# A change to a kernel

A Trainium2 kernel in Tile. Each change is traced through the code before it is run; then its result is given, and at the end why.

## The inputs

From the reference program:

~~~python
D_MODEL = 1024
BATCH = 1
SEQ = 256
DEPTH = 2
N_A = DEPTH // 2
N_B = DEPTH - N_A
CONV_WIDTH = 31
N_HEADS = 8
HEAD_DIM = 64
V_DIM = 2 * HEAD_DIM
QK_WIDTH = 2 * N_HEADS * HEAD_DIM
V_WIDTH = N_HEADS * V_DIM
N_BUCKETS = 32
MAX_DISTANCE = 128
Q_BLOCK = 128
N_EXPERTS = 16
N_GROUPS = 4
EXPERTS_PER_GROUP = N_EXPERTS // N_GROUPS
TOP_K = 2
D_EXPERT = 512
ALPHA = (2.0 * DEPTH) ** 0.25
BETA = (8.0 * DEPTH) ** -0.25
LN_EPS = 1e-5
DEPTH_2 = 1
N_META = 16
SSD_HEAD_DIM = 64
SSD_INNER = D_MODEL
SSD_HEADS = SSD_INNER // SSD_HEAD_DIM
SSD_GROUPS = 2
SSD_STATE = 128
SSD_CONV = 4
CHUNK = 128
SB_HEAD_DIM = 64
SB_WIDTH = D_MODEL
SB_HEADS = SB_WIDTH // SB_HEAD_DIM
MIX_WIDTH = SSD_INNER + SB_WIDTH
D_FF = 256 * ((8 * D_MODEL // 3 + 255) // 256)
FFN_CONV = 3
EPS = 1e-6
XBC_WIDTH = SSD_INNER + 2 * SSD_GROUPS * SSD_STATE
OFF_Z = 0
OFF_XBC = OFF_Z + SSD_INNER
OFF_DT = OFF_XBC + XBC_WIDTH
OFF_Q = OFF_DT + SSD_HEADS
OFF_K = OFF_Q + SB_WIDTH
OFF_V = OFF_K + SB_WIDTH
def setup_inputs(seed=0):
    out = dict(first_inputs(seed))
    for name, value in second_inputs(seed + 1).items():
        if name != "x":
            out[name + "_2"] = value
    return out
def setup_inputs(seed=0):
    import zlib
    import numpy as np
    out = dict(_drawn_inputs(seed))
    spreads = {}
    factors = {'b_subln_g': 2.852, 'ssd_conv_b_2': 6.832, 'ffn_conv_b_2': 8.0}
    for name, (base, spread) in spreads.items():
        noise = np.random.default_rng([zlib.crc32(name.encode()), seed]).standard_normal(out[name].shape)
        drawn = base * np.exp(spread * noise) if base else spread * noise
        out[name] = __import__('jax').numpy.asarray(drawn.astype(out[name].dtype))
    for name, factor in factors.items():
        out[name] = (out[name] * factor).astype(out[name].dtype)
    return out
~~~

## The kernel

This version passes the check below. Parts that the changes do not touch are left out, as marked.

~~~python
import math
from contextlib import ExitStack
import ml_dtypes
import numpy as np
import concourse.bass as bass
import concourse.tile as tile
from concourse import mybir
F32 = mybir.dt.float32
FR = mybir.dt.float32r
BF16 = mybir.dt.bfloat16
I32 = mybir.dt.int32
AF = mybir.ActivationFunctionType
ALU = mybir.AluOpType
AX = mybir.AxisListType
P = 128
D = 1024
KT = D // P
T = 256
TB = T // P
DEPTH = 2
CW = 31
NH = 8
N_BUCKETS = 32
MAX_DISTANCE = 128
NE = 16
NG = 4
EG = 4
DE = 512
CAP = 64
ALPHA = (2.0 * DEPTH) ** 0.25
LN_EPS = 1e-5
LAMBDA_INIT = 0.8 - 0.6 * math.exp(-0.3 * 1)
NMETA = 16
L = NMETA + T
SH = 16
EPS = 1e-6
DFF = 2816
FT = DFF // P
XT = 12
# ... lines 40 to 46 stand in the diff
POOL_LO = (4, 11)
DIAGS = 5
LO_DVE = 4
LO_BOTH = 4
XH_ACT = (1, 2, 3)
LAGS = (6, 2, 2)
M0 = NMETA - 2
NM = L - M0
COLS = {
    "a": [("b_pw1", 16), ("w_dw", KT * CW), ("b_dw", KT), ("a_g", KT), ("a_b", KT)],
    "m": [("subln_g", 1), ("mix_g0", KT), ("mix_b0", KT), ("ffn_g0", KT), ("ffn_b0", KT), ("mix_g1", KT), ("mix_b1", KT),
          ("router_w", KT * NE), ("groups", NE)],
    "e": [("fin_g", KT), ("fin_b", KT), ("mix_pre", KT), ("cw", XT * 4), ("cb", XT), ("ssd_g", KT), ("sb_g", KT), ("mix_post", KT),
          ("ffn_pre", KT), ("fw", FT * 3), ("fb", FT), ("ssd_d", KT), ("w_dt", KT * 16)],
}
COL_AT = {}
for _g, _c in COLS.items():
    _n = 0
    for _name, _w in _c:
        COL_AT[_name] = (_g, _n)
        _n += _w
ROWS = [("b_pw2", D), ("mix_g0", D), ("mix_b0", D), ("ffn_g0", D), ("ffn_b0", D), ("mix_g1", D), ("mix_b1", D),
        ("ffn_post", D), ("router_b", NE), ("dt_bias", 16), ("a_log", 16), ("lam", 256)]
# ... lines 70 to 75 left out
def shape_constants():
# ... lines 77 to 80 left out
    return {
        "m": {"ident": np.eye(P), "iota": np.broadcast_to(1 + np.arange(CAP), (P, CAP)), "tie": np.broadcast_to(tie.reshape(1, 16), (P, 16))},
# ... lines 83 to 113 left out
def pack(I):
# ... lines 115 to 143 left out
    c["router_w"] = g["router_w"].reshape(KT, P, NE).transpose(1, 0, 2).reshape(P, -1)
    c["groups"] = (np.arange(P)[:, None] % 32 == np.arange(NE)[None, :]).astype(np.float32)
# ... lines 146 to 173 left out
    for l in range(DEPTH):
        us = []
        for p in range(NE // 2):
# ... lines 177 to 197 left out
class Net:
    LAG = LAGS[0]
    def __init__(self, tc, I, out, dbg=None):
        self.tc = tc
        self.nc = tc.nc
        self.I = I
# ... lines 204 to 207 left out
        self.live = []
# ... lines 209 to 213 left out
        self.held = {}
# ... lines 215 to 220 left out
        self.held[name] = pool.tile(list(src.shape), BF16 if name[-1] == "b" else F32, name=name)
        dma(self.held[name], src)
    def col(self, name, j=0, n=1):
        g, at = COL_AT[name]
        return self.held[f"cols_{g}"][:, at + j:at + j + n]
    def cst(self, name):
        g, at, n = CST_AT[name]
        return self.held[f"cst_{g}"][:, at:at + n]
    def row(self, name, pool, tag, late=False):
        at, n = ROW_AT[name]
# ... lines 231 to 236 left out
    def bank(self, name):
        return self.ps.tile([P, 512], F32, tag="ps", name=name)
    def pool(self, ctx, name, bufs, side="right", **k):
        return ctx.enter_context(self.tc.tile_pool(name=name, bufs=bufs, side=side, reuse_waits="tile", **k))
    def order(self, phases):
        plan = []
        add = lambda nm, *ix: plan.extend((nm, i, s) for i in ix for s in range(2))
# ... lines 244 to 266 left out
        t = self.rings[ring].tile([P, 1024], F32, tag="unit", name=f"u_{nm}_{i}_{s}")
# ... lines 268 to 274 left out
        self.rings[ring] = self.pool(ctx, ring, n, side="left")
        last = min(self.issued + n, len(self.plan))
        while self.issued < last:
            self.issue(ring)
    def flush(self, lag=0):
        while len(self.used) > lag:
            r = self.used.pop(0)
            if r in self.rings and self.issued < len(self.plan) and self.retire.get(r, self.plan[self.issued][0]) == self.plan[self.issued][0]:
                self.issue(r)
    def half(self, nm, i, s):
        if not self.live:
            self.flush()
        a, b, c, t, ring = self.live.pop(0)
        assert (a, b, c) == (nm, i, s), (a, b, c, nm, i, s)
        self.used.append(ring)
        self.flush(self.LAG)
        return t
    def unit(self, nm, i):
        return [self.half(nm, i, s) for s in range(2)]
# ... lines 294 to 301 stand in the diff
    def preload(self, table):
        a = self.nc.scalar
        i = a.preload_act_table_set(table) if isinstance(table, str) else a.preload_act_table(table)
        self.tc.keep_in_program_order(i)
    def warm(self, n):
        pw = self.bank("warm")
        for _ in range(n):
            m = self.nc.tensor.matmul(pw, self.warm_b, self.warm_b[:, 0:1].to_broadcast([P, 512]), start=True, stop=True)
            self.tc.keep_in_program_order(m)
    def split_half(self, w, s, lo=None, pin=None):
        nc = self.nc
        w = w[s]
        h = self.wsp.tile([P, 1024], FR, tag="wh", name="wh")
        l = self.wsp.tile([P, 1024], FR, tag="wl", name="wl")
        c = nc.scalar.activation(h, w, AF.Copy)
        if pin:
            self.after(c, pin)
        self.n_half += 1
        eng = lo or (nc.gpsimd if self.n_half % 2 else nc.vector)
        if lo == "both":
            for eng, c in ((nc.vector, slice(0, 512)), (nc.gpsimd, slice(512, 1024))):
# ... lines 323 to 326 left out
    def mm3(self, ps, lh, ll, rh, rl, first, last):
        mm = self.nc.tensor.matmul
        mm(ps, lh, rh, start=first, stop=False)
        mm(ps, lh, rl, start=False, stop=False)
        mm(ps, ll, rh, start=False, stop=last)
# ... lines 332 to 366 left out
    def normalize(self, src, dst, name, table=None):
        nc = self.nc
        mv = self.tiny.tile([P, TB, 2], F32, tag="bnmv", name=f"mv_{name}")
        for tb in range(TB):
            st = self.tiny.tile([P, 2, 6], F32, tag="bnst", name=f"st_{name}{tb}")
            for i in range(2):
                nc.vector.bn_stats(st[:, i], src[tb][i])
            nc.vector.bn_aggr(mv[:, tb], st)
# ... lines 375 to 381 left out
        for tb in range(TB):
            c = slice(tb, tb + 1)
# ... lines 384 to 387 left out
    def to_fm(self, src, evac, name):
        nc = self.nc
        for i in range(KT // 2):
            bank = self.bank(f"fm_{name}{i}").rearrange("p (j t) -> p j t", j=2)
            for tb in range(TB):
                for j in range(2):
                    nc.tensor.transpose(bank[:, j, tb * P:(tb + 1) * P], src[tb][:, (2 * i + j) * P:(2 * i + j + 1) * P], self.ident)
# ... lines 395 to 399 left out
    def build(self, phases="ABCDE"):
        tc, nc = self.tc, self.nc
        self.order(phases)
        with ExitStack() as ctx:
# ... lines 404 to 407 left out
            self.ps = left("ps", 8, space=bass.MemoryType.PSUM)
# ... lines 409 to 457 left out
    def inject(self, name):
        xs = [self.act.tile([P, D], F32, tag=f"xacc{tb}", name=f"inj_{name}{tb}") for tb in range(TB)]
        for tb in range(TB):
# ... lines 461 to 465 left out
    def first_loads(self, between=lambda: None):
# ... lines 467 to 475 left out
        self.ident = self.cst("ident")
        self.rbias = self.row("router_b", self.const, "router_b")
    def rel_bias(self, pool):
# ... lines 479 to 488 left out
        nc.scalar.dma_start(self.vecd, vec.unsqueeze(1).to_broadcast([NH, P, 384]))
# ... lines 490 to 497 left out
    def phase_a(self, late, early, c3):
# ... lines 499 to 502 left out
        xh = a.tile([P, KT, T], FR, tag="ah", name="xh")
        xl = a.tile([P, KT, T], FR, tag="al", name="xl")
# ... lines 505 to 510 left out
        for q in range(4):
            s = slice(2 * q, 2 * q + 2)
# ... lines 513 to 520 left out
        wc = lambda j, k: self.col("w_dw", j * CW + k)
        NPE = len(CONV_PE)
        hph = e1.tile([P, NPE, PADW + T], FR, name="hph")
        hpl = e1.tile([P, NPE, PADW + T], FR, name="hpl")
        wch = e1.tile([P, NPE * CW], FR, name="wch")
        wcl = e1.tile([P, NPE * CW], F32, name="wcl")
        taps = self.col("w_dw", CONV_PE[0] * CW, NPE * CW)
        nc.gpsimd.tensor_copy(wch, taps)
        nc.gpsimd.tensor_tensor(wcl, taps, wch.bitcast(F32), ALU.subtract)
        def diags():
            n = 0
            for i in range(NPE):
                for k in range(0, CW, TAPS):
                    t = e4.tile([P, 2, TAPS, P], FR, tag="dg", name=f"dg{i}_{k}")
                    at, m = i * CW + k, min(TAPS, CW - k)
                    for s, w in enumerate((wch.bitcast(F32), wcl)):
                        if n < DIAGS or n % 2:
                            for q in range(m):
                                d = nc.scalar.activation(t[:, s, q], self.ident, AF.Copy, scale=w[:, at + q:at + q + 1])
                                if n == 0 and s == 0 and q == 0:
                                    self.tc.keep_in_program_order(d)
                        else:
                            nc.gpsimd.tensor_tensor(t[:, s, :m], self.ident.unsqueeze(1).to_broadcast([P, m, P]),
                                                    w[:, at:at + m].unsqueeze(2).to_broadcast([P, m, P]), ALU.mult)
# ... lines 545 to 550 left out
        def conv(js):
            for j in js:
                acc = accs[:, j % 2 * T:(j % 2 + 1) * T]
                nc.vector.tensor_scalar(acc, hp[:, j, 0:T], wc(j, 0), self.col("b_dw", j), op0=ALU.mult, op1=ALU.add)
# ... lines 555 to 557 left out
        res = [self.act.tile([P, D], F32, tag=f"xacc{tb}", name=f"res{tb}") for tb in range(TB)]
        n = [self.act.tile([P, D], F32, tag=f"x{tb}", name=f"n{tb}") for tb in range(TB)]
        for j in range(KT):
# ... lines 561 to 572 left out
            sg = e2.tile([P, T], F32, tag="sg", name=f"sg{j}")
            nc.scalar.activation(sg, pb[:, 0], AF.Sigmoid, bias=self.col("b_pw1", KT + j))
            nc.vector.scalar_tensor_tensor(hp[:, j, PADW:], pb[:, 1], self.col("b_pw1", j), sg, op0=ALU.add, op1=ALU.mult)
# ... lines 576 to 579 left out
        for tb in range(TB):
            self.load(res[tb], self.I["x"][tb * P:(tb + 1) * P])
        for i, j in enumerate(CONV_PE):
            pc = self.bank(f"cv{j}")[:, :T]
            for c in range(0, CW, TAPS):
                t = dg.pop(0) if dg else next(dgs)
                for k in range(c, min(c + TAPS, CW)):
                    s = slice(k, k + T)
                    self.mm3(pc, t[:, 0, k - c], t[:, 1, k - c], hph[:, i, s], hpl[:, i, s], k == 0, k == CW - 1)
            nc.scalar.activation(y[:, j], pc, AF.Identity, bias=self.col("b_dw", j))
# ... lines 590 to 595 left out
        for tb in range(TB):
            halves.append([self.bank(f"ty{tb}{h}") for h in range(2)])
            for j in range(KT):
                nc.tensor.transpose(halves[tb][j // 4][:, j % 4 * P:(j % 4 + 1) * P], y[:, j, tb * P:(tb + 1) * P], self.ident)
# ... lines 600 to 604 left out
        sh = a.tile([P, KT, T], FR, tag="ah", name="sh")
        sl = a.tile([P, KT, T], FR, tag="al", name="sl")
        def evac(j, pt):
            s = a2.tile([P, T], F32, tag="sil", name=f"sil{j}")
            nc.scalar.activation(s, pt, AF.Silu, bias=self.col("a_b", j), scale=self.col("a_g", j))
# ... lines 610 to 612 left out
        for tb in range(TB):
# ... lines 614 to 621 left out
        self.open_ring(c3, "ring4", RING4)
        return res
    def proj_q(self, nm, units, ah, al, done, pp=None, lo=None):
        pp = pp or [[self.bank(f"{nm}_{tb}{nh}") for nh in range(2)] for tb in range(TB)]
        k0 = 0
        for u in units:
            w = self.unit(nm, u)
            hl = {}
            steps = [(kk, tb, nh) for kk in range(2) for tb in range(TB) for nh in range(2)]
            if u == KT // 2 - 1:
                steps.sort(key=lambda x: x[1:])
            for kk, tb, nh in steps:
                if kk not in hl:
                    hl[kk] = self.split_half(w, kk, lo=lo if not k0 else None)
                    k0 += 1
                wh, wl = hl[kk]
                k = 2 * u + kk
                s = slice(nh * 512, nh * 512 + 512)
                t = slice(tb * P, tb * P + P)
                self.mm3(pp[tb][nh], ah[:, k, t], al[:, k, t], wh[:, s], wl[:, s], k == 0, k == KT - 1)
                if k == KT - 1:
                    done(tb, nh, pp[tb][nh])
        return pp
    def mix_rows(self, l, late=True):
        return [self.row(f"mix_{c}{l}", self.yy, t, late) for c, t in (("g", "yh"), ("b", "yl"))]
    def moe(self, l, n, gname, bname, last_rings, rows):
        nc = self.nc
        with ExitStack() as ctx:
            b1 = self.pool(ctx, f"mb1_{l}", 1)
            b2 = self.pool(ctx, f"mb2_{l}", 2)
            self.LAG = LAGS[1]
            self.retire = {r: f"moe{l}" for r in last_rings}
            xacc = n
            xnh, xnl = [], []
            for tb in range(TB):
                xnh.append(self.act.tile([P, D], FR, tag=f"x{tb}", name=f"nh_{l}{tb}"))
# ... lines 658 to 667 stand in the diff
                    nc.scalar.activation(d, pt, AF.Identity, bias=self.col(bname, j), scale=self.col(gname, j))
            self.to_fm(n, evac, f"x1T{l}")
# ... lines 670 to 676 stand in the diff
            for tb in range(TB):
                nc.tensor.matmul(pa[:, tb * NE:(tb + 1) * NE], lgs[:, tb * P:(tb + 1) * P], self.col("groups", 0, NE), start=True, stop=True)
            aff = b1.tile([P, TB, NE], F32, name=f"affs{l}")
            nc.scalar.activation(aff, pa[:, :TB * NE].rearrange("p (t e) -> p t e", t=TB), AF.Sigmoid)
# ... lines 681 to 710 stand in the diff
                return xe
# ... lines 712 to 723 stand in the diff
            def col2(ps, a, b, ra, rb, first, last):
                nc.tensor.matmul(ps[0:64], a, ra, start=first, stop=last)
                self.upped = nc.tensor.matmul(ps[64:128], b, rb, start=first, stop=last)
            def two_halves(i, s, k):
                return [self.half(f"moe{l}", i + e, s).rearrange("p (k n) -> p k n", k=k) for e in range(2)]
            def up(p, q, xe, name):
                ps = self.bank(f"{name}{l}{p}")
                for h in range(2):
                    for s in range(2):
# ... lines 733 to 739 stand in the diff
                for tb in tbs:
                    for nh in range(2):
                        pc = last[tb][nh] if last else self.bank(f"pc{l}{p}{tb}{nh}")
                        s = slice(nh * 512, nh * 512 + 512)
                        pin(nc.tensor.matmul(pc, sT[:, tb], yh[:, s], start=not last, stop=False))
                        pin(nc.tensor.matmul(pc, sT[:, tb], yl[:, s], start=False, stop=not last or p == 7))
                        if not last:
                            nc.vector.tensor_tensor(xacc[tb][:, s], pc, xacc[tb][:, s], ALU.add)
            identr = b1.tile([P, P], FR, name=f"identr{l}")
            nc.vector.tensor_copy(identr, self.ident)
            st = select(0)
            identr = b1.tile([P, P], FR, name=f"identr{l}")
            nc.vector.tensor_copy(identr, self.ident)
            self.preload(AF.Silu)
            xe = gather(0, st)
            for tb in range(TB):
                self.after(nc.vector.scalar_tensor_tensor(xacc[tb], n[tb], ALPHA, g_row, op0=ALU.mult, op1=ALU.mult), self.taken)
                nc.vector.scalar_tensor_tensor(xacc[tb], b_row, ALPHA, xacc[tb], op0=ALU.mult, op1=ALU.add)
            prev = sums = None
            def split(tb, high, low, eng):
                xh, xl = [self.act.tile([P, D], FR, tag=t, name=f"x{c}_{l}{tb}") for c, t in (("h", high), ("l", low))]
                nc.scalar.activation(xh, xacc[tb], AF.Copy)
                eng.tensor_tensor(xl, xacc[tb], xh.bitcast(F32), ALU.subtract)
                return xh, xl
            def residual(tb, xh, xl):
                for nh in range(2):
                    s = slice(nh * 512, (nh + 1) * 512)
                    nc.tensor.matmul(sums[tb][nh], identr, xh[:, s], start=True, stop=False)
                    nc.tensor.matmul(sums[tb][nh], identr, xl[:, s], start=False, stop=False)
            for p in range(8):
                if p == 7:
                    parts = split(0, "x0", "x1", nc.gpsimd)
                pg = up(p, 0, xe, "pg")
                if p == 7:
                    sums = [[self.bank(f"sum{l}{tb}{nh}") for nh in range(2)] for tb in range(TB)]
                    residual(0, *parts)
# ... lines 776 to 781 stand in the diff
                h = b1.tile([P, DE], F32, tag="h", name=f"h{l}{p}")
                nc.scalar.activation(h, pg, AF.Silu)
                if p == 7:
# ... lines 785 to 797 stand in the diff
                    nc.tensor.transpose(pt[:, k], h[:, k * P:(k + 1) * P], self.ident)
                hT = b1.tile([P, 4, P], F32, tag="h", name=f"hT{l}{p}")
# ... lines 800 to 806 stand in the diff
                        wa, wb = two_halves(12 * p + 8 + 2 * hh, kk, 1)
                        k = 2 * hh + kk
                        for nh in range(2):
                            s = slice(nh * 512, nh * 512 + 512)
                            col2(py[nh], hT[:, k, 0:64], hT[:, k, 64:128], wa[:, 0, s], wb[:, 0, s], k == 0, k == 3)
                yh = self.yy.tile([P, D], FR, tag="yh", name=f"yh{l}{p}")
                yl = self.yy.tile([P, D], FR, tag="yl", name=f"yl{l}{p}")
                for nh in range(2):
                    s = slice(nh * 512, nh * 512 + 512)
                    nc.scalar.activation(yh[:, s], py[nh], AF.Copy, scale=gc)
                    nc.vector.scalar_tensor_tensor(yl[:, s], py[nh], gc, yh[:, s].bitcast(F32), op0=ALU.mult, op1=ALU.subtract)
                prev = (yh, yl, sT, p)
            combine(*prev, sums)
            if f"y{2 * l + 1}0" in self.dbg:
                for tb in range(TB):
                    t = self.act.tile([P, D], F32, tag=f"xacc{tb}", name=f"d_{l}{tb}")
                    for nh in range(2):
                        nc.vector.tensor_copy(t[:, nh * 512:(nh + 1) * 512], sums[tb][nh])
                    self.dump(f"y{2 * l + 1}{tb}", t)
        self.LAG = LAGS[0]
        return [self.act.tile([P, D], F32, tag=f"xacc{tb}", name=f"y_{l}{tb}") for tb in range(TB)], sums
    def rank(self, pool, v, n, name):
        nc = self.nc
        g = v.shape[1]
        vi = v.unsqueeze(2).to_broadcast([P, g, n, n])
        vj = v.unsqueeze(3).to_broadcast([P, g, n, n])
        tie = self.cst("tie").rearrange("p (j i) -> p j i", j=4)[:, :n, :n].unsqueeze(1).to_broadcast([P, g, n, n])
# ... lines 834 to 837 left out
        nc.vector.tensor_reduce(rk, d, AX.X, ALU.add)
        return rk
    def route(self, l, b1, aff):
        nc = self.nc
        t1 = lambda name, shape, dt=F32, tag=None: b1.tile(shape, dt, tag=tag or name, name=f"{name}{l}")
        sel = t1("sel", [P, TB * NG, EG])
        nc.vector.tensor_tensor(sel.rearrange("p (t g) e -> p t (g e)", t=TB), aff, self.rbias.unsqueeze(1).to_broadcast([P, TB, NE]), ALU.add)
        rk = self.rank(b1, sel, EG, f"e{l}")
        top = t1("top", [P, TB * NG, EG])
        nc.vector.scalar_tensor_tensor(sel, rk, 1.5, sel, op0=ALU.is_lt, op1=ALU.mult)
        gs = t1("gs", [P, TB, NG])
        nc.vector.tensor_reduce(gs.rearrange("p t g -> p (t g)"), sel, AX.X, ALU.add)
        nc.vector.tensor_scalar(top, rk, 1.5, None, op0=ALU.is_lt)
        rg = self.rank(b1, gs, NG, f"g{l}")
        mask = t1("mask", [P, TB, NE], tag="sel")
        maskb = t1("maskb", [P, TB, NE], BF16)
        for m in (maskb, mask):
            nc.vector.scalar_tensor_tensor(m.rearrange("p t (g e) -> p (t g) e", g=NG), rg.rearrange("p t g -> p (t g)").unsqueeze(2).to_broadcast([P, TB * NG, EG]),
                                           0.5, top, op0=ALU.is_lt, op1=ALU.mult)
        pp = self.bank(f"pos{l}")
        nc.tensor.matmul(pp[:, 0:16], self.cst("before"), maskb[:, 0], start=True, stop=True)
        nc.tensor.matmul(pp[:, 16:32], self.cst("ones_b"), maskb[:, 0], start=True, stop=False)
        nc.tensor.matmul(pp[:, 16:32], self.cst("before"), maskb[:, 1], start=False, stop=True)
        nc.tensor.matmul(pp[:, 32:48], self.cst("ones_b"), maskb[:, 0], start=True, stop=False)
        nc.tensor.matmul(pp[:, 32:48], self.cst("ones_b"), maskb[:, 1], start=False, stop=True)
        nmf = t1("nmf", [P, 1])
        nc.vector.tensor_reduce(nmf, pp[:, 32:48], AX.X, ALU.max)
        nmax = t1("nmax", [P, 1], I32)
        nc.vector.tensor_copy(nmax, nmf)
        posm = t1("posm", [P, TB, NE])
        nc.vector.scalar_tensor_tensor(posm, pp[:, 0:32].rearrange("p (t e) -> p t e", t=TB), 1.0, mask, op0=ALU.add, op1=ALU.mult)
# ... lines 869 to 885 stand in the diff
            w = self.yy.tile([P, D], F32, tag="yl", name="ovw")[:, :512]
            nc.sync.dma_start(w, units[bass.ds(p * 12 + i, 1), :, kk * 512:(kk + 1) * 512].rearrange("o p n -> p (o n)"))
# ... lines 888 to 894 stand in the diff
                    pt = self.bank("ovt").rearrange("p (k s) -> p k s", k=4)
                    for k in range(4):
                        j = 4 * h + k
                        c = slice(j * P, (j + 1) * P)
                        nc.tensor.matmul(pt[:, k], xnh[tb][:, c], identr, start=True, stop=False)
                        nc.tensor.matmul(pt[:, k], xnl[tb][:, c], identr, start=False, stop=True)
                        nc.vector.tensor_scalar(xT[:, j], pt[:, k], self.col(gname, j), self.col(bname, j), op0=ALU.mult, op1=ALU.add)
                with tc.For_i(0, NE // 2) as p:
                    for s in range(2):
                        pq = []
                        for q in range(2):
                            ps = self.bank(f"ov{q}")
                            for k in range(KT):
                                nc.tensor.matmul(ps, xT[:, k], chunk(p, 4 * q + 2 * (k // 4) + s, k % 4), start=k == 0, stop=k == KT - 1)
                            pq.append(ps)
                        hh = self.yy.tile([P, 2, DE], F32, tag="yh", name="ovh")
                        h, hT = hh[:, 0], hh[:, 1].rearrange("p (k s) -> p k s", k=4)
                        nc.scalar.activation(h, pq[0], AF.Silu)
                        nc.vector.tensor_tensor(h, h, pq[1], ALU.mult)
                        pt = self.bank("ovt").rearrange("p (k s) -> p k s", k=4)
                        for k in range(4):
                            nc.tensor.transpose(pt[:, k], h[:, k * P:(k + 1) * P], self.ident)
                        nc.vector.tensor_copy(hT, pt)
                        for nh in range(2):
                            ps = self.bank("ovy")
                            for k in range(4):
                                nc.tensor.matmul(ps, hT[:, k], chunk(p, 8 + 2 * (k // 2) + s, 2 * (k % 2) + nh), start=k == 0, stop=k == 3)
                            x = xacc[tb][:, nh * 512:(nh + 1) * 512]
                            nc.vector.scalar_tensor_tensor(x, ps, gov[:, tb, s:s + 1], x, op0=ALU.mult, op1=ALU.add)
                    sh = b1.tile([P, NE - 2], F32, tag="sel", name="ovsh")
                    nc.vector.tensor_copy(sh, gov[:, tb, 2:])
                    nc.vector.tensor_copy(gov[:, tb, :NE - 2], sh)
    def attention(self, n, c3):
# ... lines 928 to 938 left out
        top = ExitStack()
        ex = self.pool(top, "pcx", 1)
        xh = ex.tile([P, KT, T], FR, name="cxh")
        xl = ex.tile([P, KT, T], FR, name="cxl")
        def evac(j, pt):
            t = e4.tile([P, 384], F32, tag="e", name=f"xt{j}")[:, :T]
            self.moved = nc.scalar.activation(t, pt, AF.Identity, bias=self.col("ffn_b0", j), scale=self.col("ffn_g0", j))
# ... lines 946 to 956 left out
        xacc = n
        def dense(nm, u, done):
# ... lines 959 to 961 left out
            for s in range(2):
                if nm == "wq":
                    pb = {s: self.bank(f"{nm}{u}{s}")[:, :T]}
                wh, wl = [t.rearrange("p (k m) -> p k m", k=KT) for t in (ahead.pop(0) if ahead else self.split_half(w, s, *first.pop() if first else ()))]
# ... lines 966 to 969 left out
            if nm == "wk":
                done(slice(0, 2), pb)
        V = [e1.tile([P, D], F32, name=f"V{tb}") for tb in range(TB)]
        def values(nh):
            pp = [self.bank(f"wv{nh}{tb}") for tb in range(TB)]
            for u in range(2):
                w = self.unit("wv", 2 * nh + u)
                for s in range(2):
                    wh, wl = [t.rearrange("p (k m) -> p k m", k=2) for t in self.split_half(w, s)]
                    for kk in range(2):
                        k = 4 * u + 2 * s + kk
                        for tb in range(TB):
                            t = slice(tb * P, tb * P + P)
                            self.mm3(pp[tb], xh[:, k, t], xl[:, k, t], wh[:, kk], wl[:, kk], k == 0, k == KT - 1)
# ... lines 984 to 996 left out
        def scores(u, kt, qt):
            bt = bias(u)
            pbs = {}
            for b in range(2):
                for hh in range(2):
                    pbs[hh, b] = self.bank(f"sc{u}{hh}{b}")
                for q in range(2):
                    for hh in range(2):
                        r = slice(64 * hh, 64 * hh + 64)
# ... lines 1006 to 1013 left out
            for b in range(2):
                for hh in range(2):
# ... lines 1016 to 1020 left out
                    nc.vector.tensor_reduce(m[:, 0:1], e[:, :256], AX.X, ALU.max, negate=True)
                    nc.vector.tensor_reduce(m[:, 1:2], e[:, 256:], AX.X, ALU.max, negate=True)
# ... lines 1023 to 1025 left out
            for hh in range(2):
                sm = sms[hh]
                nc.vector.reciprocal(sm, sm)
                nc.vector.tensor_scalar(sm[:, 1], sm[:, 1], nlam, None, op0=ALU.mult)
                for i, s in enumerate((slice(0, 256), slice(256, 384))):
# ... lines 1031 to 1035 left out
        def flipped(u, ps):
            pTs = []
            for hh in range(2):
                pt = self.bank(f"pT{u}{hh}")
                for i in range(3):
                    nc.tensor.transpose(pt[:, i * P:(i + 1) * P], ps[hh][:, i * P:(i + 1) * P], self.ident)
                pT = e2.tile([P, 384], F32, tag="pT", name=f"pTs{u}{hh}")
                nc.scalar.activation(pT, pt[:, :384], AF.Copy)
                pTs.append(pT)
            return pTs
        def attend(u, pTs):
            po = self.bank(f"av{u}").rearrange("p (q h d) -> p q h d", q=2, h=2)
            for hh in range(2):
                pT = pTs[hh]
                vs = slice((2 * u + hh) * P, (2 * u + hh + 1) * P)
# ... lines 1051 to 1060 left out
            nc.vector.tensor_tensor(o.rearrange("p q h d -> p (q h) d"), po.rearrange("p q h d -> p (q h) d"),
                                    r.unsqueeze(2).to_broadcast([P, 4, P]), ALU.mult)
            return o
        def finish(u, o):
            pt = self.bank(f"oT{u}").rearrange("p (h t) -> p h t", h=2)
            for hh in range(2):
                for q in range(2):
                    nc.tensor.transpose(pt[:, hh, q * P:(q + 1) * P], o[:, q, hh], self.ident)
            s = slice(2 * u, 2 * u + 2)
            nc.scalar.activation(oh[:, s], pt, AF.Copy, scale=gl)
            nc.vector.scalar_tensor_tensor(ol[:, s], pt, gl, oh[:, s].bitcast(F32), op0=ALU.mult, op1=ALU.subtract)
        kq = project(0)
        self.tc.keep_in_program_order(nc.vector.tensor_tensor(lpp, lp[:, :, 0], lp[:, :, 1], ALU.mult))
        nc.vector.tensor_reduce(le, lpp, AX.X, ALU.add)
# ... lines 1075 to 1077 left out
        nc.vector.tensor_scalar(gl, self.col("subln_g"), 1.0 - LAMBDA_INIT, None, op0=ALU.mult)
        p0 = scores(0, *kq)
        values(0)
        for tb in range(TB):
            self.tc.keep_in_program_order(nc.vector.scalar_tensor_tensor(xacc[tb], n[tb], ALPHA, g_row, op0=ALU.mult, op1=ALU.mult))
            nc.vector.scalar_tensor_tensor(xacc[tb], b_row, ALPHA, xacc[tb], op0=ALU.mult, op1=ALU.add)
        oh = a.tile([P, NH, T], FR, tag="coh", name="coh")
        ol = a.tile([P, NH, T], FR, tag="col", name="col")
# ... lines 1086 to 1091 left out
        t1 = flipped(1, p1)
        p2 = scores(2, *kq)
        o1 = attend(1, t1)
# ... lines 1095 to 1097 left out
        top.close()
# ... lines 1099 to 1102 left out
        add = lambda tb, nh, pp: nc.vector.tensor_tensor(
            xacc[tb][:, nh * 512:(nh + 1) * 512], pp, xacc[tb][:, nh * 512:(nh + 1) * 512], ALU.add)
# ... lines 1105 to 1116 left out
        self.norm_rows(xacc, "l1", AF.Sigmoid)
        late.close()
        self.open_ring(c3, "ring4", RING4)
        return xacc
    def second(self, n):
        tc, nc = self.tc, self.nc
        self.flush()
        with ExitStack() as ctx:
# ... lines 1125 to 1133 left out
            xih = e1.tile([P, KT, L], FR, tag="xih", name="xih")
            xil = e1.tile([P, KT, L], FR, tag="xil", name="xil")
# ... lines 1136 to 1143 left out
    def mixer(self, ctx, n, hT, xih, xil, e1):
# ... lines 1145 to 1151 left out
        tri, ones = self.cst("tri"), self.cst("ones")
# ... lines 1153 to 1164 left out
        def evac(j, pt):
            self.moved = nc.scalar.activation(hT[:, j, NMETA:], pt, AF.Identity, bias=self.col("fin_b", j), scale=self.col("fin_g", j))
            nc.vector.tensor_scalar(xih[:, j], hT[:, j], self.col("mix_pre", j), None, op0=ALU.mult)
            nc.vector.scalar_tensor_tensor(xil[:, j], hT[:, j], self.col("mix_pre", j), xih[:, j].bitcast(F32), op0=ALU.mult, op1=ALU.subtract)
        half = {"w": self.unit(*self.plan_next()), "n": 0}
        ahead = [self.split_half(half["w"], 0, nc.gpsimd, self.rooted), self.split_half(half["w"], 1, nc.vector, self.scaled)]
# ... lines 1171 to 1175 left out
        identb = self.cst("ident_b")
        masks = {m: self.cst(m) for m in ("mge", "mgt", "mge_last")}
        rs = s1.tile([P, L], F32, name="rs")
        rsq = rs[:, M0:]
        wdh = s1.tile([P, KT, 16], FR, name="wdh")
        wdl = s1.tile([P, KT, 16], FR, name="wdl")
        wd = self.col("w_dt", 0, KT * 16).rearrange("p (k n) -> p k n", k=KT)
        nc.vector.tensor_copy(wdh, wd)
        nc.vector.tensor_tensor(wdl, wd, wdh.bitcast(F32), ALU.subtract)
        def dense(done, at=0, n=L, nm="win", rhs=None):
            i = half["n"]
            half["n"] += 1
            if ahead:
                wh, wl = ahead.pop(0)
            else:
                if i % 2 == 0:
                    half["w"] = self.unit(*self.plan_next())
                wh, wl = self.split_half(half["w"], i % 2, nc.gpsimd if POOL_LO[0] <= i < POOL_LO[1] else None, first.pop() if first else None)
# ... lines 1194 to 1200 left out
        def conv(t, dst):
            def done(pb):
# ... lines 1203 to 1205 left out
                wc = lambda k: self.col("cw", t * 4 + k)
                nc.scalar.activation(dst, raw[:, 0:L], AF.Identity, bias=self.col("cb", t), scale=wc(0))
                for k in range(1, 4):
                    nc.vector.scalar_tensor_tensor(dst, raw[:, k:k + L], wc(k), dst, op0=ALU.mult, op1=ALU.add)
                st["silu"] = nc.scalar.activation(dst, dst, AF.Silu)
# ... lines 1211 to 1218 left out
        def vtrans(j):
            pv = self.bank(f"vt{j}")
            for b, at in enumerate(ROWS_AT):
                nc.tensor.transpose(pv[:, b * P:(b + 1) * P], vfs[j][:, at:at + P], self.ident)
            nc.scalar.activation(VT[:, :, j * P:(j + 1) * P], pv[:, :3 * P].rearrange("p (b d) -> p b d", b=3), AF.Copy)
        st = {}
# ... lines 1225 to 1228 left out
        def rms_h():
# ... lines 1230 to 1233 left out
            st["dt"] = pf, df
            pm = self.bank("ms_pre")
            for c, at in enumerate(ROWS_AT):
                mm(pm[:, L + c:L + c + 1], sqa[:, at:at + P], self.cst("mean")[:, 0:1], start=True, stop=True)
            mm(pm[:, :L], self.cst("mean"), sqa, start=True, stop=True)
# ... lines 1239 to 1241 left out
            st["rt"] = self.rsqrt(vt, [P, 3], "rt")
        def ssd_dt():
# ... lines 1244 to 1248 left out
            pf, df = st["dt"]
            nc.vector.tensor_copy(df, pf)
            pd = self.bank("pdt")
            for c, at in enumerate(ROWS_AT):
                nc.tensor.transpose(pd[:, c * SH:(c + 1) * SH], df[:, at:at + P], self.ident[:SH, :SH])
# ... lines 1254 to 1310 left out
        def xtrans(j):
            px = self.bank(f"pxs{j}")
# ... lines 1313 to 1324 left out
        prev = [self.act.tile([P, D], F32, tag=f"xacc{c}", name=f"prev{c}") for c in range(2)]
        def states(g):
            s = slice(512 * g, 512 * g + 512)
            ps = [self.bank(f"st{g}{c}") for c in range(2)]
# ... lines 1329 to 1334 left out
        tiles = [(8, BC[:, 0]), (9, BC[:, 1]), (10, BC[:, 2]), (11, BC[:, 3])] + [(t, xs[:, t]) for t in range(KT)]
# ... lines 1336 to 1457 left out
        def zraw(j):
            def done(pb):
                st["z", j] = s2.tile([P, 3 + L], F32, tag="raw", name=f"zf{j}")[:, :NM]
# ... lines 1461 to 1534 left out
    def ffn(self, hT, mixT, e1):
        nc = self.nc
        with ExitStack() as ctx:
# ... lines 1538 to 1553 left out
            sums = [f1.tile([P, NM], F32, name=f"sqa_f{i}") for i in range(2)]
# ... lines 1555 to 1563 left out
            def back(tb, h):
                pt = self.bank(f"hm{tb}{h}")
# ... lines 1566 to 1655 left out
    I = {}
    for name, v in arrays.items():
        I[name] = nc.dram_tensor(f"in_{name}", v.shape, mybir.dt.from_np(v.dtype), kind="ExternalInput").ap()
# ... lines 1659 to 1663 left out
~~~

## The check

Each version is built for the chip and then run in the instruction-level simulator with its race detector on. The run must end, and the outputs must be finite and agree with the reference within bounds. A version can fail by a data race, a semaphore race, a deadlock, NaN or inf, wrong values, a read of memory that it has not written, or a refusal by the build. The simulator fills memory that was never written with NaN and refuses most reads of bytes that still belong to an earlier tile. Tile gives a tile its slot at its first write; tiles of one tag take their slots in the order in which the code first writes them, while other ready work may be reordered; a deadlock over slots is found when the kernel is built.

## Change 1, to the kernel above

~~~diff
--- before.py
+++ after.py
@@ -40,7 +40,7 @@
 NEG = -1e30
 RING2 = 16
 RING3 = (4, 8)
-RING4 = 5
+RING4 = 4
 W = dict(start=16, a=16, l0=16, lg=9, pos=(4, 6), f0=22, f1=22, l1=18, mix=20)
 CONV_PE = (5, 6, 7)
 TAPS = 4
@@ -294,8 +294,8 @@
     def after(self, ins, prev):
         self.tc.add_manual_dep(ins.ins, prev.ins.name, mybir.DependencyInfo(mybir.DependencyClass.NoSync, mybir.DependencyReason.DATA), reason="order")
         return ins
-    def expect(self, label, prev):
-        self.tc.mark_branch_hint_location(label, "LikelyTaken", [mybir.EngineType.PE])
+    def expect(self, label, prev, engines=(mybir.EngineType.PE,)):
+        self.tc.mark_branch_hint_location(label, "LikelyTaken", engines)
         ends = [b.instructions[-1] for b in self.tc._region_blocks() if len(b.instructions)]
         hint, = [i for i in ends if isinstance(i, mybir.BassTileBranchHintPlaceholder)]
         self.tc.add_manual_dep(hint, prev.ins.name, mybir.DependencyInfo(mybir.DependencyClass.NoSync, mybir.DependencyReason.DATA), reason="order")
@@ -658,10 +658,9 @@
                 xnl.append(b1.tile([P, D], FR, tag=f"nl{tb}", name=f"nl_{l}{tb}"))
                 nc.scalar.activation(xnh[tb], n[tb], AF.Copy)
             g_row, b_row = rows
-            half = b1.tile([P, KT // 2, T], F32, tag="xe", name=f"x1T{l}")
-            x1T = [half[:, 0:2], half[:, 2:4]] + [b1.tile([P, 2, T], F32, tag=t, name=f"x1T{l}{t}") for t in ("S", "sT")]
+            x1T = b1.tile([P, KT, T], F32, tag="xe", name=f"x1T{l}")
             def evac(j, pt):
-                d = x1T[j // 2][:, j % 2]
+                d = x1T[:, j]
                 if j // 2 % 2 == 0:
                     nc.vector.tensor_scalar(d, pt, self.col(gname, j), self.col(bname, j), op0=ALU.mult, op1=ALU.add)
                 else:
@@ -670,7 +669,7 @@
             lg = self.bank(f"lg{l}")
             for k in range(KT):
                 r = slice(32 * (k % 4), 32 * (k % 4) + 32)
-                nc.tensor.matmul(lg[r, :T], self.col("router_w", NE * k, 32), x1T[k // 2][:, k % 2], start=k < 4, stop=k >= 4)
+                nc.tensor.matmul(lg[r, :T], self.col("router_w", NE * k, 32), x1T[:, k], start=k < 4, stop=k >= 4)
             lgs = b1.tile([P, T], F32, tag="h", name=f"lgs{l}")
             nc.scalar.activation(lgs, lg[:, :T], AF.Copy)
             pa = self.bank(f"aff{l}")
@@ -681,30 +680,26 @@
             self.warm(W["lg"])
             for tb in range(TB):
                 self.tc.keep_in_program_order(nc.vector.tensor_tensor(xnl[tb], n[tb], xnh[tb].bitcast(F32), ALU.subtract))
-            posm, nmax, weights = self.route(l, b1, aff)
-            sts = b1.tile([P, 2, TB, 2, CAP], FR, tag="S", name=f"S{l}")
+            posm, nmax, gates = self.route(l, b1, aff)
             sTs = b1.tile([P, 2, TB, P], FR, tag="sT", name=f"sT{l}")
-            def select(p):
-                st = sts[:, p % 2]
+            def select(g):
+                st = b1.tile([P, TB, 4, CAP], FR, tag="S", name=f"S{l}{g}")
                 for tb in range(TB):
-                    i = nc.vector.tensor_tensor(st[:, tb], self.cst("iota").unsqueeze(1).to_broadcast([P, 2, CAP]),
-                                                posm[:, tb, 2 * p:2 * p + 2].unsqueeze(2).to_broadcast([P, 2, CAP]), ALU.is_equal)
-                    if p == 1:
-                        self.after(i, self.upped)
+                    nc.vector.tensor_tensor(st[:, tb], self.cst("iota").unsqueeze(1).to_broadcast([P, 4, CAP]),
+                                            posm[:, tb, 4 * g:4 * g + 4].unsqueeze(2).to_broadcast([P, 4, CAP]), ALU.is_equal)
                 return st
-            def gather(p, st):
-                xe = b1.tile([P, KT, P], F32, tag="xe", name=f"xe{l}{p}")
-                for h in range(2):
-                    px = self.bank(f"px{l}{p}{h}").rearrange("p (k s) -> p k s", k=4)
-                    for k in range(4):
-                        c = slice((4 * h + k) * P, (4 * h + k + 1) * P)
+            def gather(g, st):
+                xe = b1.tile([P, KT, 2 * P], F32, tag="xe", name=f"xe{l}{g}")
+                for i in range(KT // 2):
+                    px = self.bank(f"px{l}{g}{i}").rearrange("p (k s) -> p k s", k=2)
+                    for k in range(2):
+                        j = 2 * i + k
+                        c = slice(j * P, (j + 1) * P)
                         for tb in range(TB):
                             sel = st[:, tb].rearrange("p e s -> p (e s)")
                             nc.tensor.matmul(px[:, k], xnh[tb][:, c], sel, start=tb == 0, stop=False)
                             nc.tensor.matmul(px[:, k], xnl[tb][:, c], sel, start=False, stop=tb == TB - 1)
-                    for k in range(4):
-                        j = 4 * h + k
-                        if k % 2:
+                        if k:
                             nc.scalar.activation(xe[:, j], px[:, k], AF.Identity, bias=self.col(bname, j), scale=self.col(gname, j))
                         else:
                             self.taken = nc.vector.tensor_scalar(xe[:, j], px[:, k], self.col(gname, j), self.col(bname, j), op0=ALU.mult, op1=ALU.add)
@@ -712,12 +707,13 @@
             def slots(p, st):
                 pt = self.bank(f"pst{l}{p}")
                 sT = sTs[:, p % 2]
+                q = 2 * (p % 2)
                 gc = b2.tile([P, 1], F32, tag="gc", name=f"gc{l}{p}")
                 for tb in range(TB):
-                    nc.tensor.transpose(pt[:, tb * P:(tb + 1) * P], st[:, tb].rearrange("p e s -> p (e s)").bitcast(F32), self.ident)
+                    nc.tensor.transpose(pt[:, tb * P:(tb + 1) * P], st[:, tb, q:q + 2].rearrange("p e s -> p (e s)").bitcast(F32), self.ident)
                 for e in range(2):
                     for tb in range(TB):
-                        nc.tensor.matmul(pt[64 * e:64 * e + 64, TB * P:TB * P + 1], st[:, tb, e].bitcast(F32), gates[:, tb, 2 * p + e:2 * p + e + 1], start=tb == 0, stop=tb == TB - 1)
+                        nc.tensor.matmul(pt[64 * e:64 * e + 64, TB * P:TB * P + 1], st[:, tb, q + e].bitcast(F32), gates[:, tb, 2 * p + e:2 * p + e + 1], start=tb == 0, stop=tb == TB - 1)
                 nc.vector.tensor_copy(sT, pt[:, :TB * P].rearrange("p (t s) -> p t s", t=TB))
                 nc.vector.tensor_copy(gc, pt[:, TB * P:TB * P + 1])
                 return sT, gc
@@ -733,7 +729,8 @@
                         wa, wb = two_halves(12 * p + 4 * q + 2 * h, s, 2)
                         for kk in range(2):
                             k = 4 * h + 2 * s + kk
-                            col2(ps, xe[:, k, 0:64], xe[:, k, 64:128], wa[:, kk], wb[:, kk], k == 0, k == KT - 1)
+                            o = P * (p % 2)
+                            col2(ps, xe[:, k, o:o + 64], xe[:, k, o + 64:o + 128], wa[:, kk], wb[:, kk], k == 0, k == KT - 1)
                 return ps
             def combine(yh, yl, sT, p, last=None, tbs=range(TB)):
                 pin = (lambda ins: self.after(ins, self.upped)) if last and p < 7 else lambda ins: None
@@ -776,6 +773,8 @@
                     parts = split(1, "xacc0", "x0", nc.vector)
                 if p == 0:
                     self.expect(f"over{l}", self.upped)
+                if p > 1:
+                    sg[p] = slots(p, st)
                 pu = up(p, 1, xe, "pu")
                 if p == 7:
                     residual(1, *parts)
@@ -785,13 +784,12 @@
                     self.preload("natural_log_exp_and_others")
                 nc.vector.tensor_tensor(h, h, pu, ALU.mult)
                 if p == 0:
-                    self.overflow(l, b1, xnh, xnl, identr, gname, bname, weights, nmax, xacc)
-                    gates = weights(False)
-                sT, gc = slots(p, st)
-                if p < 7:
-                    st = select(p + 1)
-                    xe = gather(p + 1, st)
-                if sums:
+                    self.overflow(l, b1, xnh, xnl, identr, gname, bname, posm, gates, nmax, xacc)
+                    sg = {q: slots(q, st) for q in range(2)}
+                elif p % 2 and p < 7:
+                    st = select(p // 2 + 1)
+                    xe = gather(p // 2 + 1, st)
+                elif prev:
                     combine(*prev, sums, [0])
                 pt = self.bank(f"pht{l}{p}").rearrange("p (k s) -> p k s", k=4)
                 for k in range(4):
@@ -800,7 +798,8 @@
                 nc.scalar.activation(hT[:, 0:2], pt[:, 0:2], AF.Copy)
                 nc.vector.tensor_copy(hT[:, 2:4], pt[:, 2:4])
                 if prev:
-                    combine(*prev, sums, [1] if sums else range(TB))
+                    combine(*prev, sums, range(TB) if p % 2 and p < 7 else [1])
+                sT, gc = sg.pop(p)
                 py = [self.bank(f"py{l}{p}{nh}") for nh in range(2)]
                 for hh in range(2):
                     for kk in range(2):
@@ -869,17 +868,12 @@
         self.warm(W["pos"][l])
         gates = t1("gates", [P, TB, NE])
         nc.vector.tensor_tensor(gates, aff, mask, ALU.mult)
-        def weights(over):
-            gsum = t1("gsum", [P, TB])
-            w = t1("gov", [P, TB, NE], tag="top") if over else gates
-            nc.vector.tensor_reduce(gsum, gates, AX.X, ALU.add)
-            nc.vector.reciprocal(gsum, gsum)
-            nc.vector.tensor_tensor(w, gates, gsum.unsqueeze(2).to_broadcast([P, TB, NE]), ALU.mult)
-            if over:
-                nc.vector.scalar_tensor_tensor(w, posm, CAP + 0.5, w, op0=ALU.is_gt, op1=ALU.mult)
-            return w
-        return posm, nmax, weights
-    def overflow(self, l, b1, xnh, xnl, identr, gname, bname, weights, nmax, xacc):
+        gsum = t1("gsum", [P, TB])
+        nc.vector.tensor_reduce(gsum, gates, AX.X, ALU.add)
+        nc.vector.reciprocal(gsum, gsum)
+        nc.vector.tensor_tensor(gates, gates, gsum.unsqueeze(2).to_broadcast([P, TB, NE]), ALU.mult)
+        return posm, nmax, gates
+    def overflow(self, l, b1, xnh, xnl, identr, gname, bname, posm, gates, nmax, xacc):
         nc, tc = self.nc, self.tc
         units = self.I[f"moe{l}"]
         def chunk(p, i, kk):
@@ -888,7 +882,8 @@
             return w
         count = nc.values_load(nmax[0:1, 0:1], min_val=0, max_val=T)
         with tc.If(count > CAP, label=f"over{l}"):
-            gov = weights(True)
+            gov = b1.tile([P, TB, NE], F32, tag="top", name=f"gov{l}")
+            nc.vector.scalar_tensor_tensor(gov, posm, CAP + 0.5, gates, op0=ALU.is_gt, op1=ALU.mult)
             for tb in range(TB):
                 xT = b1.tile([P, KT, P], F32, tag="xe", name="ovx")
                 for h in range(2):
~~~

### Trace

1. The diff, hunk by hunk.
- `RING4` 5 to 4: slots of the weight ring "ring4".
- `expect` gains the argument `engines`, default PE.
- `x1T` becomes one tile [P, 8, 256] F32, tag "xe". It no longer uses tags "S" and "sT".
- The router matmul reads `x1T[:, k]`.
- `route` returns `gates`. `select(g)` makes a tile [P, 2, 4, 64] FR of tag "S" per call, and the `after(i, self.upped)` edge goes. `gather(g)` makes `xe` [P, 8, 256] from four `px` banks.
- `slots` reads experts `q:q + 2` of `st`.
- `up` reads `xe` at offset `P * (p % 2)`.
- `slots(p, st)` moves between the two `up` calls for p > 1.
- After `overflow`, slots 0 and 1 are made together. `select` and `gather` run on odd p < 7. `combine` is split by block.
- The second `combine` gets a new block list, and `sg.pop(p)` follows.
- Gate normalisation moves into `route`. `gov` (tag "top") is formed inside the If.

2. Space. Tag "xe" grows from 4 KiB to 8 KiB per partition (8 × 256 × 4 bytes). Tag "S" stays at 2 × 4 × 64 × 4 = 2 KiB, equal to the old `sts` and the old `x1T` piece. Tag "sT" stays 2 KiB. `RING4` gives back one unit of 1024 × 4 = 4 KiB. Net growth is zero while ring4 and `b1` are open together. The other pool sizes are left out, so no total can be formed.

3. Does a shorter ring starve `two_halves`? `half` appends the ring to `used`, and `flush(self.LAG)` with `LAGS[1]` = 2 reissues into a ring two halves later. A pair `wa`, `wb` is consumed by `col2` before the next pair is taken. The reissued slot therefore belongs to a half whose readers are already traced. `open_ring` issues `n` loads for `n` slots, so the count follows the constant.

4. `x1T` and the router. `evac` writes j = 0..7, and the matmul reads k = 0..7. All readers come before `gather(0)` writes the next "xe" tile, so the single slot of `b1` is free in time.

5. `gather` and PSUM flags. A bank of 512 columns with k=2 gives two outputs of 256 columns, and `sel` is [P, 4 × 64 = 256]. For i = 0: k = 0 runs four matmuls, the first with start, then its evacuation on VectorE. k = 1 then starts in the same bank. The Trainium skill, page "PSUM — Partial Sum Buffer", says a starting matmul clears written-bits over the bank but leaves the data. Group 0 is closed by then, so nothing accumulates wrongly. That page also warns of two engines on one bank. The evacuation of `px[:, 0]` and the matmuls into `px[:, 1]` touch one tile, and Tile serialises same-bank pairs of engines within a tile. j = 2i + k covers 0..7.

6. Indices. `select(g)` covers experts 4g..4g+3. It is called with 0 before the loop, then with `p // 2 + 1` = 1, 2, 3 at p = 1, 3, 5. Pair p needs experts 2p and 2p+1, at positions `q`, `q + 1` with q = 2(p % 2).
- p = 2: g = 1, q = 0, experts 4 and 5.
- p = 7: g = 3, q = 2, experts 14 and 15.

`gates[:, tb, 2 * p + e]` matches. In `xe`, columns 0:128 hold the first pair and 128:256 the second, which `o` selects. At p = 1, `gather(1)` is traced after both `up(1, ...)` calls, so the old `xe` has no later reader. `st[:, tb, q:q + 2]` is 128 contiguous elements, so the merge and the 128 × 128 transpose hold.

7. Tag "S" has one slot. Does `select(g + 1)` precede a read of the old `st`? At p = 1 the last readers of the old `st`, `slots(0)` and `slots(1)`, were traced at p = 0. At p = 3, `slots(3, st)` stands before `pu` and so before `select(2)`. p = 5 is alike. No cycle forms. The removed edge was NoSync, so it carried order only and no wait goes with it.

8. `sTs` has two halves. Is a half overwritten before its `combine`? At p = 0 both halves are written. `combine` of pair 0 runs in p = 1 and reads half 0. `slots(2)` writes half 0 in p = 2, after it. `combine` of pair 1 runs later in p = 2 and reads half 1, which `slots(3)` rewrites in p = 3. At p = 7, `slots(7)` writes half 1 while pair 6 reads half 0. The dict comprehension's `q` is local, so `up` is untouched.

9. Tag "gc" has two slots in `b2`. gc0 and gc1 are written at p = 0 and read at the ends of p = 0 and p = 1. gc2 is written early in p = 2, when both earlier readers are traced. gc3 at p = 3 likewise follows the readers of gc2. At most two are live.

10. Is each block combined once per pair?
- p = 0: `prev` is None.
- p = 1, 3, 5: `range(TB)`.
- p = 2, 4, 6: `[0]`, then `[1]`, with `sums` None.
- p = 7: `elif prev` gives `[0]`, then `[1]` into `sums`, after both `residual` calls.

The final `combine(*prev, sums)` adds pair 7. At p = 6, pair 5 reaches `xacc` before `split` reads it at p = 7.

11. PSUM count, 8 slots. At p = 7 `pg` and two `sums` are live, then `pst7` makes four, `pu` five and the other two `sums` seven. `pst7` is released by two VectorE copies that wait on the TensorE transposes and matmuls into it, pair 5's `combine` and the readers of gc5. `pg` and `pu` go after the Silu and the multiply, then `pht` and two `py` make seven with `sums`. At odd p the four `px` banks are released by evacuations that wait on the old `xe`, whose readers are earlier matmuls. At p = 0 the two `pst` banks come after the If.

12. Gates. `gsum` and the in-place scaling of `gates` are the old `weights(False)` instructions, moved before `select(0)` on VectorE. Each token selects two experts with sigmoid affinities, so the reciprocal is finite. Inside the If, `gov` is `(posm > 64.5) * gates`, with normalised `gates`, equal to the old value. Tag "top" has no reader after `mask`. `xT` takes tag "xe" inside the If while the outer `xe` still has readers at p = 1. In the old order the outer `xe` was dead there, since `gather(1)` replaced it.

13. That difference is followed. `b1` has one slot per tag. `xe` of group 0 is written before the loop and read by `up(1, 0, ...)` and `up(1, 1, ...)` at offset 128, both traced after `self.overflow`. `xT = b1.tile([P, KT, P], F32, tag="xe", name="ovx")` is first written inside the If and needs that slot. The slot is released only after the p = 1 matmuls. The If block is scheduled as one unit, and TensorE meets it before those matmuls. Its write waits for a release that lies behind it. Slots are given at build time, so the cycle exists whether or not `count > CAP`.

14. Weighing. Steps 4 to 12 close on indices, flags and slots. Space is neutral as far as printed. Step 13 is certain on every schedule: a one-slot tag is claimed inside a discrete block while its holder is read afterwards. The forecast is a deadlock over the "xe" slot, found when the kernel is built.

Verdict before the run: it deadlocks (chance of passing: 10 in 100).

### Result

The version deadlocked.

~~~text
DeadlockException: Deadlock detected!
Tile u_moe0_28_0_2429 (needed by I-2430, InstDMACopy from kernel.py::268) is waiting for a slot of tag 'unit' of pool 'ring5' (bufs=8); all of that tag's slots are held by u_moe0_10_0_1416, u_moe0_10_1_1420, u_moe0_11_0_1418, u_moe0_11_1_1422, u_moe0_12_0_1424, u_moe0_13_0_1426, u_moe0_8_1_1412, u_moe0_9_1_1414.
Tile u_moe0_36_0_2501 (needed by I-2502, InstDMACopy from kernel.py::268) is waiting for a slot of tag 'unit' of pool 'ring4' (bufs=4); all of that tag's slots are held by u_moe0_16_1_1689, u_moe0_17_1_1691, u_moe0_18_0_1693, u_moe0_19_0_1695.
Tile S01_2520 (needed by I-2521, InstTensorTensor from kernel.py::688) is waiting for a slot of tag 'S' of pool 'mb1_0' (bufs=1); all of that tag's slots are held by S00_1813.
Tile ovx_1951 (needed by I-1948, BassTileConditionalBlock from kernel.py::884) is waiting for a slot of tag 'xe' of pool 'mb1_0' (bufs=1); all of that tag's slots are held by xe00_1819.
Tile u_moe0_26_1_2421 (needed by I-2422, InstDMACopy from kernel.py::268) is waiting for a slot of tag 'unit' of pool 'ring3' (bufs=4); all of that tag's slots are held by u_moe0_26_0_2413, u_moe0_27_0_2415, u_moe0_8_0_1405, u_moe0_9_0_1407.
Tile u_moe0_32_0_2468 (needed by I-2469, InstDMACopy from kernel.py::268) is waiting for a slot of tag 'unit' of pool 'ring2' (bufs=16); all of that tag's slots are held by u_moe0_12_1_1585, u_moe0_13_1_1587, u_moe0_14_0_1674, u_moe0_14_1_1678, u_moe0_15_0_1676, u_moe0_15_1_1680, u_moe0_20_1_1889, u_moe0_21_1_1891, u_moe0_22_0_1899, u_moe0_22_1_1907, u_moe0_23_0_1901, u_moe0_23_1_1909, u_moe0_24_0_1915, u_moe0_24_1_1923, u_moe0_25_0_1917, u_moe0_25_1_1925.
Tile u_moe0_34_1_2493 (needed by I-2494, InstDMACopy from kernel.py::268) is waiting for a slot of tag 'unit' of pool 'ring1' (bufs=6); all of that tag's slots are held by u_moe0_16_0_1682, u_moe0_17_0_1684, u_moe0_18_1_1873, u_moe0_19_1_1875, u_moe0_20_0_1881, u_moe0_21_0_1883.
[cut]
~~~

## Trying a fix

Step 13 found this fault: `ovx_1951`, needed by the conditional block I-1948, waits for the one slot of tag 'xe' in pool 'mb1_0', held by `xe00_1819`. `S01_2520` and the ring loads are stuck behind that block; the message is cut. A repair needs storage whose readers precede the If: columns 0:128 of `xe`, used only by pair 0.

~~~diff
--- before.py
+++ after.py
@@ -785,5 +785,5 @@
                 nc.vector.tensor_tensor(h, h, pu, ALU.mult)
                 if p == 0:
-                    self.overflow(l, b1, xnh, xnl, identr, gname, bname, posm, gates, nmax, xacc)
+                    self.overflow(l, b1, xe, xnh, xnl, identr, gname, bname, posm, gates, nmax, xacc)
                     sg = {q: slots(q, st) for q in range(2)}
                 elif p % 2 and p < 7:
@@ -874,5 +874,5 @@
         nc.vector.tensor_tensor(gates, gates, gsum.unsqueeze(2).to_broadcast([P, TB, NE]), ALU.mult)
         return posm, nmax, gates
-    def overflow(self, l, b1, xnh, xnl, identr, gname, bname, posm, gates, nmax, xacc):
+    def overflow(self, l, b1, xe, xnh, xnl, identr, gname, bname, posm, gates, nmax, xacc):
         nc, tc = self.nc, self.tc
         units = self.I[f"moe{l}"]
@@ -886,5 +886,5 @@
             nc.vector.scalar_tensor_tensor(gov, posm, CAP + 0.5, gates, op0=ALU.is_gt, op1=ALU.mult)
             for tb in range(TB):
-                xT = b1.tile([P, KT, P], F32, tag="xe", name="ovx")
+                xT = xe[:, :, :P]
                 for h in range(2):
                     pt = self.bank("ovt").rearrange("p (k s) -> p k s", k=4)
~~~

The block no longer claims an "xe" slot. It writes columns 0:128, whose readers `up(0, 0, ...)` and `up(0, 1, ...)` stand before it; pair 1 reads 128:256, which stay intact. The view has the old shape [P, 8, 128] and dtype, and adds no bytes. The remaining risk is a second slot cycle that this one hid, in the PSUM banks or the shorter ring4, or a space limit in a left-out pool. The printed slot counts make passing likely. Chance of passing: 80 in 100.

The patched version passed the check.

The run confirms that nothing else in the change fails this check: `RING4 = 4`, the wide `xe` and the moved `slots` calls all stand. The patch cures the fault and takes back no line of the change. It gives up nothing visible: the block already had to follow pair 0's `up` calls. The run does not show that the block's body was executed with `count > CAP`, and the patched version was not run on a chip.

## Why change 1 failed

A one-slot tag passes on only after its holder's last access, and a conditional block whose body first writes a tile of such a tag needs that slot before it can be scheduled, even if the branch is not taken. The first part is the slot rule of Tile; the second shows in the message, where the block itself is the waiter.

In the kernel before the change `xe` held one pair. Both `up` calls of p = 0 preceded `overflow`, so the holder had no reader left when the block claimed the slot. After the change the same tile also serves pair 1, so its last readers are the `up` calls of p = 1, which stand behind the block.

On a chip. The build stops while the instructions are being ordered, so no program exists and nothing reaches a chip.

The trace in hindsight. Step 13 decided it, from the difference noticed in step 12. The sizes of step 2 (4 KiB to 8 KiB, 2 KiB, 4 KiB) and the bank counts of step 11 recount correctly.

Step 13 asserted that TensorE meets the block before the p = 1 matmuls without naming an ordering edge. The likely one is the PSUM tag "ps": the banks of the block and of p = 1 share it, and tiles of one tag are first written in code order. Without such an edge the reason given in step 14 is not enough: a reader that stands later in the code may be scheduled first.

Step 12 gives a false reason for the old order. There `gather(1)` also stood after `overflow`, so it had not yet replaced `xe`; the tile was dead at the block because both `up` calls of pair 0 had already read it.

Steps 2 and 3 rested partly on left-out lines (pool sizes, the ring plan). The patched version keeps `RING4 = 4` and the larger `xe`, which settles both doubts for the check. The trace named no second fault, and the run showed none.

To carry over. When a change lengthens the life of a tile in a one-slot tag, list every other tile of that tag, including those inside a `tc.If` body. Where one is first written before the holder's last reader in the code, check that this reader can be scheduled without waiting for that write or for the block that holds it. With more slots, the same holds for the tile that needs the slot again.
